# A change to a kernel

A Trainium2 kernel in Tile. Each change is traced through the code before it is run; then its result is given, and at the end why.

## The inputs

From the reference program:

~~~python
D_MODEL = 2048
BATCH = 1
SEQ = 256
DEPTH = 1
D_CONV = D_MODEL // 2
CONV_GROUPS = 16
CONV_WIDTH = 3
D_ATTN = D_MODEL - D_CONV
N_HEADS = 8
HEAD_DIM = D_ATTN // N_HEADS
D_MIX = D_CONV + D_ATTN
D_IN = 4 * D_CONV + 4 * D_ATTN
MOBA_BLOCK = 256
MOBA_TOPK = 3
Q_CHUNK = 64
EPS = 1e-6
kernel_name = "hymba_conv_moba_hybrid"
_drawn_inputs = setup_inputs
def setup_inputs(seed: int = 0) -> dict:
    key = jax.random.key(seed)
    ks = jax.random.split(key, 9)
    x = jax.random.normal(ks[0], (BATCH, SEQ, D_MODEL), jnp.float32)
    norm_gain = 1.0 + 0.1 * jax.random.normal(ks[1], (DEPTH, D_MODEL), jnp.float32)
    w_in = jax.random.normal(ks[2], (DEPTH, D_MODEL, D_IN), jnp.float32) * D_MODEL ** -0.5
    conv_w = jax.random.normal(ks[3], (DEPTH, CONV_WIDTH, D_CONV), jnp.float32) * CONV_WIDTH ** -0.5
    q_norm_gain = 1.0 + 0.1 * jax.random.normal(ks[4], (DEPTH, HEAD_DIM), jnp.float32)
    k_norm_gain = 1.0 + 0.1 * jax.random.normal(ks[5], (DEPTH, HEAD_DIM), jnp.float32)
    conv_out_gain = 1.0 + 0.1 * jax.random.normal(ks[6], (DEPTH, D_CONV), jnp.float32)
    attn_out_gain = 1.0 + 0.1 * jax.random.normal(ks[7], (DEPTH, D_ATTN), jnp.float32)
    w_out = jax.random.normal(ks[8], (DEPTH, D_MIX, D_MODEL), jnp.float32) * D_MIX ** -0.5
    return {"x": x, "norm_gain": norm_gain, "w_in": w_in, "conv_w": conv_w,
            "q_norm_gain": q_norm_gain, "k_norm_gain": k_norm_gain,
            "conv_out_gain": conv_out_gain, "attn_out_gain": attn_out_gain, "w_out": w_out}
def setup_inputs(seed=0):
    import zlib
    import numpy as np
    out = dict(_drawn_inputs(seed))
    spreads = {}
    factors = {}
    for name, (base, spread) in spreads.items():
        noise = np.random.default_rng([zlib.crc32(name.encode()), seed]).standard_normal(out[name].shape)
        drawn = base * np.exp(spread * noise) if base else spread * noise
        out[name] = __import__('jax').numpy.asarray(drawn.astype(out[name].dtype))
    for name, factor in factors.items():
        out[name] = (out[name] * factor).astype(out[name].dtype)
    return out
~~~

## The kernel

This version passes the check below.

~~~python
from contextlib import ExitStack
import numpy as np
import concourse.bass as bass
import concourse.tile as tile
from concourse import mybir
from concourse._compat import with_exitstack
from concourse.masks import make_identity
F32 = mybir.dt.float32
FR = mybir.dt.float32r
BF16 = mybir.dt.bfloat16
AF = mybir.ActivationFunctionType
OP = mybir.AluOpType
AX = mybir.AxisListType
P = 128
SEQ = 256
NT = SEQ // P
DM = 2048
KT = DM // P
DG = 1024
CW = 512
HD = 128
NH = DG // HD
HPC = CW // HD
PK = 2
EPS = 1e-6
MASKED = -3.0e38
ORDER = (("q", 0, 8), ("k", 0, 10), ("v", 0, 12), ("q", 1, 9), ("k", 1, 11), ("v", 1, 13),
         ("za", 0, 14), ("za", 1, 15),
         ("h", 0, 0), ("c", 0, 4), ("b", 0, 2), ("z", 0, 6),
         ("h", 1, 1), ("c", 1, 5), ("b", 1, 3), ("z", 1, 7))
G_IN, G_Q, G_K, G_C, G_A = 0, 16, 17, 18, 26
NPAR = 34
LEAD = 3
NWARM = 8
@with_exitstack
def hybrid_layer(ctx: ExitStack, tc: tile.TileContext, xT, x, w_in, w_out, par, conv_w, out):
    nc = tc.nc
    cst = ctx.enter_context(tc.tile_pool(name="cst", bufs=1))
    wp = ctx.enter_context(tc.tile_pool(name="wp", bufs=LEAD + 2))
    tp = ctx.enter_context(tc.tile_pool(name="tp", bufs=1))
    ps = ctx.enter_context(tc.tile_pool(name="ps", bufs=4, space=bass.MemoryType.PSUM))
    ctx.enter_context(tc.manual_schedule())
    def t2k(shape=(P, CW)):
        return tp.tile(list(shape), F32, name="t2k", bufs=14)
    def aux():
        return ps.tile([P, CW], F32, name="aux")
    prm = cst.tile([P, NPAR], F32, name="prm")
    warm = cst.tile([P, CW], BF16, name="warm")
    nc.vector.memset(warm, 0.0)
    a = aux()
    for i in range(NWARM):
        nc.tensor.matmul(a, warm[:, :P], warm, start=i == 0, stop=i == NWARM - 1)
    spark = cst.tile([P, 1], F32, name="spark")
    nc.scalar.activation(spark, warm[:, :1], AF.Copy)
    neg_half = cst.tile([P, NT * HPC], F32, name="neg_half")
    nc.gpsimd.memset(neg_half, -0.5)
    ident = cst.tile([P, P], F32, name="ident")
    make_identity(nc, ident)
    msk = cst.tile([P, 3, P], F32, name="msk")
    nc.gpsimd.memset(msk, 0.0)
    for b in (0, 2):
        nc.gpsimd.affine_select(out=msk[:, b], in_=msk[:, b], compare_op=OP.is_ge, fill=MASKED, base=0,
                                pattern=[[-1, P]], channel_multiplier=1)
    todo = {}
    def at(slot, f, *args):
        todo.setdefault(slot, []).append((f, args))
    def rsqrt_mean(dst, ssq, n, count):
        ms = tp.tile([P, NT * HPC], F32, name="ms", bufs=4)
        nc.vector.tensor_scalar(ms[:, :n], ssq, 1.0 / count, EPS, op0=OP.mult, op1=OP.add)
        nc.gpsimd.tensor_tensor(dst, ms[:, :n], neg_half[:, :n], op=OP.pow)
    def sum_squares(dst, src):
        junk = tp.tile([P, CW], BF16, name="junk", bufs=2)
        nc.scalar.activation(junk, src, AF.Square, accum_out=dst)
    xh = cst.tile([P, KT, SEQ], FR, name="xh")
    xl = cst.tile([P, KT, SEQ], FR, name="xl")
    x_raw = {}
    def load_xT(k, n):
        if k % PK == 0:
            x_raw[k // PK] = t2k((P, PK, SEQ))
        nc.sync.dma_start(x_raw[k // PK][:, k % PK:k % PK + n], xT[:, k:k + n])
        if k == 0:
            nc.sync.dma_start(prm, par)
    def split_x(k):
        src, g = x_raw[k // PK][:, k % PK], prm[:, G_IN + k:G_IN + k + 1]
        nc.scalar.activation(xh[:, k], src, AF.Copy, scale=g)
        nc.vector.scalar_tensor_tensor(xl[:, k], src, g, xh[:, k].bitcast(F32), op0=OP.mult, op1=OP.subtract)
    rx = cst.tile([P, NT], F32, name="rx")
    ssq_x = cst.tile([P, NT, DM // CW], F32, name="ssq_x")
    def load_x(n, t):
        r = t2k()
        nc.sync.dma_start(r, x[t * P:(t + 1) * P, n * CW:(n + 1) * CW])
        return r
    def x_squares(n, t, r):
        sum_squares(ssq_x[:, t, n:n + 1], r)
    def group_rms(r, ssq, n):
        tot = tp.tile([P, NT], F32, name="tot", bufs=2)
        nc.vector.tensor_reduce(tot, ssq, axis=AX.X, op=OP.add)
        rsqrt_mean(r, tot, NT, n)
    qkT, v_sb, o_sb, sq, ssq_h, r_h, qn = {}, {}, {}, {}, {}, {}, {}
    den = cst.tile([P, NT, NH], F32, name="den")
    rden = cst.tile([P, NT, NH], F32, name="rden")
    scale = HD ** -0.5
    def head_squares(key, t, acc):
        sq[key, t] = tp.tile([P, HPC, HD], F32, name="sq", bufs=2)
        nc.scalar.activation(sq[key, t], acc, AF.Square)
    def head_rms(key):
        ssq_h[key] = tp.tile([P, NT, HPC], F32, name="ssq", bufs=2)
        for t in range(NT):
            nc.vector.tensor_reduce(ssq_h[key][:, t], sq.pop((key, t)), axis=AX.X, op=OP.add)
            nc.vector.tensor_scalar(ssq_h[key][:, t], ssq_h[key][:, t], rx[:, t:t + 1], rx[:, t:t + 1],
                                    op0=OP.mult, op1=OP.mult)
        r_h[key] = tp.tile([P, NT, HPC], F32, name="r", bufs=2)
        rsqrt_mean(r_h[key].rearrange("p t h -> p (t h)"), ssq_h[key].rearrange("p t h -> p (t h)"), NT * HPC, HD)
    def head_norm(key, t, acc):
        f = tp.tile([P, HPC], F32, name="f", bufs=2)
        nc.vector.tensor_scalar(f, r_h[key][:, t], rx[:, t:t + 1], None, op0=OP.mult)
        qn[key, t] = t2k((P, HPC, HD))
        nc.vector.tensor_mul(qn[key, t], acc.rearrange("p (h d) -> p h d", h=HPC),
                             f[:, :, None].to_broadcast([P, HPC, HD]))
    def head_transposes(key, t, col):
        a = aux()
        for i in range(HPC):
            nc.tensor.transpose(a[:, i * P:(i + 1) * P], qn[key, t][:, i], ident)
        if t == 0:
            qkT[key] = tp.tile([P, HPC, SEQ], F32, name="qkT", bufs=4)
        return a
    def head_transposed(key, t, col, a):
        nc.scalar.activation(qkT[key][:, :, t * P:(t + 1) * P], a.rearrange("d (h t) -> d h t", h=HPC), AF.Copy,
                             scale=prm[:, col:col + 1])
    def then(slot, f, g, *args):
        r = f(*args)
        at(slot, g, *args, r)
    sc, mx, pr, pT = {}, {}, {}, {}
    def scores(h):
        c, i = divmod(h, HPC)
        q, k = qkT["q", c], qkT["k", c]
        a = sc[h] = aux()
        nc.tensor.matmul(a[:, :P], q[:, i, :P], k[:, i, :P], start=True, stop=True)
        nc.tensor.matmul(a[:, P:3 * P], q[:, i, P:], k[:, i, :], start=True, stop=True)
    parts = ((0, slice(0, P)), (1, slice(P, 3 * P)))
    def mask(h):
        s = pr[h] = tp.tile([P, 3 * P], F32, name="s", bufs=3)
        mx[h] = tp.tile([P, NT], F32, name="mx", bufs=2)
        m = msk.rearrange("p b k -> p (b k)")
        for t, sl in parts:
            nc.vector.tensor_tensor_reduce(out=s[:, sl], in0=sc[h][:, sl], in1=m[:, sl], scale=-scale, scalar=3.0e38,
                                           op0=OP.add, op1=OP.min, accum_out=mx[h][:, t:t + 1])
    def exponent(h):
        p = tp.tile([P, 3 * P], F32, name="p", bufs=3)
        for t, sl in parts:
            nc.scalar.activation(p[:, sl], pr[h][:, sl], AF.Exp, scale=-1.0, bias=mx[h][:, t:t + 1],
                                 accum_out=den[:, t, h:h + 1])
        pr[h] = p
    def p_transposes(h):
        nc.vector.reciprocal(rden[:, :, h], den[:, :, h])
        a = pT[h] = aux()
        for b in range(3):
            nc.tensor.transpose(a[:, b * P:(b + 1) * P], pr[h][:, b * P:(b + 1) * P], ident)
    def p_transposed(h):
        a, pT[h] = pT[h], tp.tile([P, 3 * P], F32, name="pT", bufs=2)
        nc.scalar.activation(pT[h], a[:, :3 * P], AF.Copy)
    def attend(h):
        c, i = divmod(h, HPC)
        a = sc[h] = aux()
        v0, v1 = (v_sb[c, t][:, i * HD:(i + 1) * HD] for t in range(NT))
        nc.tensor.matmul(a[:, :HD], pT[h][:, :P], v0, start=True, stop=True)
        nc.tensor.matmul(a[:, HD:2 * HD], pT[h][:, P:2 * P], v0, start=True, stop=False)
        nc.tensor.matmul(a[:, HD:2 * HD], pT[h][:, 2 * P:], v1, start=False, stop=True)
    def attended(h):
        c, i = divmod(h, HPC)
        if i == 0:
            for t in range(NT):
                o_sb[c, t] = t2k((P, HPC, HD))
        for t in range(NT):
            nc.scalar.activation(o_sb[c, t][:, i], sc[h][:, t * HD:(t + 1) * HD], AF.Copy, scale=rden[:, t, h:h + 1])
    yh = cst.tile([P, KT, SEQ], FR, name="yh")
    yl = cst.tile([P, KT, SEQ], FR, name="yl")
    ssq_a = cst.tile([P, NT, 2], F32, name="ssq_a")
    ssq_c = cst.tile([P, NT, 2], F32, name="ssq_c")
    r_a = cst.tile([P, NT], F32, name="r_a")
    r_c = cst.tile([P, NT], F32, name="r_c")
    ys = {}
    def y_gate(key, r, t, o, z):
        y = ys[key, t] = t2k()
        nc.vector.scalar_tensor_tensor(y, o, r[:, t:t + 1], z, op0=OP.mult, op1=OP.mult)
    def y_transposes(key, b, kt, col):
        a = aux()
        for j in range(2):
            for t in range(NT):
                nc.tensor.transpose(a[:, (j * NT + t) * P:(j * NT + t + 1) * P],
                                    ys[key, t][:, (b + j) * P:(b + j + 1) * P], ident)
        return a
    def y_transposed(key, b, kt, col, a):
        for j in range(2):
            src, g = a[:, j * SEQ:(j + 1) * SEQ], prm[:, col + j:col + j + 1]
            nc.scalar.activation(yh[:, kt + j], src, AF.Copy, scale=g)
            nc.vector.scalar_tensor_tensor(yl[:, kt + j], src, g, yh[:, kt + j].bitcast(F32),
                                           op0=OP.mult, op1=OP.subtract)
    def y_out(slot, key, kt, col):
        for b in (0, 2):
            at(slot + b // 2, then, slot + b // 2 + 1, y_transposes, y_transposed, key, b, kt + b, col + b)
    def flat(o):
        return o.rearrange("p h d -> p (h d)")
    h_sb, u_sb, cv, yc, z_sb, cw, sh = {}, {}, {}, {}, {}, {}, {}
    def conv_weights(c):
        cw[c] = tp.tile([P, 3, CW], F32, name="cw", bufs=1)
        nc.gpsimd.dma_start(cw[c], conv_w[:, c * CW:(c + 1) * CW].partition_broadcast(P))
    def shift(c):
        for s in (1, 2):
            for t in range(NT):
                sh[c, s, t] = t2k()
            nc.vector.memset(sh[c, s, 0][:s], 0.0)
            nc.gpsimd.dma_start(sh[c, s, 1][:s], u_sb[c, 0][P - s:])
            for t in range(NT):
                nc.gpsimd.dma_start(sh[c, s, t][s:112 + s], u_sb[c, t][:112])
                nc.gpsimd.dma_start(sh[c, s, t][112 + s:], u_sb[c, t][112:P - s])
    def conv_now(c, t):
        cv[c, t] = t2k()
        nc.vector.tensor_mul(cv[c, t], u_sb[c, t], cw[c][:, 2])
    def conv_tap(c, t, s):
        nc.vector.tensor_mul(sh[c, s, t], sh[c, s, t], cw[c][:, 2 - s])
        nc.vector.tensor_add(cv[c, t], cv[c, t], sh[c, s, t])
    def scaled(dst, key, c, t, acc, func, tag="t2k"):
        d = dst[key] = t2k() if tag == "t2k" else tp.tile([P, CW], F32, name=tag, bufs=4)
        nc.scalar.activation(d, acc, func, scale=rx[:, t:t + 1])
    def gated(dst, c, t, acc, other):
        d = dst[c, t] = t2k()
        nc.vector.scalar_tensor_tensor(d, acc, rx[:, t:t + 1], other[c, t], op0=OP.mult, op1=OP.mult)
    def finish(name, c, accs, e):
        T = range(NT)
        if name in ("q", "k"):
            key, col = (name, c), G_Q if name == "q" else G_K
            for t in T:
                at(e + 1, head_squares, key, t, accs[t])
                at(e + 4 + t, head_norm, key, t, accs[t])
                at(e + 6 + t, then, e + 7 + t, head_transposes, head_transposed, key, t, col)
            at(e + 2, head_rms, key)
        elif name == "v":
            for t in T:
                at(e + 1, scaled, v_sb, (c, t), c, t, accs[t], AF.Copy, "v")
            for i in range(HPC):
                h, b = c * HPC + i, e + 2 + 2 * i
                for d, f in enumerate((scores, mask, exponent, p_transposes, p_transposed, attend, attended)):
                    at(b + d, f, h)
        elif name == "h":
            for t in T:
                at(e + 1, scaled, h_sb, (c, t), c, t, accs[t], AF.Copy)
        elif name == "za":
            for t in T:
                at(e + 1, scaled, z_sb, ("a", c, t), c, t, accs[t], AF.Silu)
        elif name == "z":
            for t in T:
                at(e + 1, scaled, z_sb, ("c", c, t), c, t, accs[t], AF.Silu)
                at(e + 2, lambda c=c, t=t: y_gate(("c", c), r_c, t, yc[c, t], z_sb["c", c, t])) if c else None
        elif name == "c":
            for t in T:
                at(e + 1, gated, u_sb, c, t, accs[t], h_sb)
                at(e + 2, conv_now, c, t)
                for s in (1, 2):
                    at(e + 3 + 2 * t + s, conv_tap, c, t, s)
            at(e + 2, shift, c)
        elif name == "b":
            for t in T:
                at(e + 1, gated, yc, c, t, accs[t], cv)
                at(e + 2, lambda c=c, t=t: sum_squares(ssq_c[:, t, c:c + 1], yc[c, t]))
    ends = {(name, c): (n + 1) * (KT // PK) - 1 for n, (name, c, _) in enumerate(ORDER)}
    half = KT // 2
    attn_ks, conv_ks = list(range(half, KT, PK)), list(range(0, half, PK))
    pieces = [(w_in[col], "x", n, k) for n, (_, _, col) in enumerate(ORDER) for k in range(0, KT, PK)]
    for n, ks in ((0, attn_ks), (1, attn_ks), (0, conv_ks), (1, conv_ks), (2, attn_ks + conv_ks),
                  (3, attn_ks + conv_ks)):
        pieces += [(w_out[n], "y", n, k) for k in ks]
    NX = len(ORDER) * (KT // PK)
    raws, ws = {}, {}
    def load(j):
        if j < len(pieces):
            src, _, _, k = pieces[j]
            raw = raws[j] = wp.tile([P, PK, CW], F32, name="raw")
            if j < SINGLE:
                for i in range(PK):
                    nc.sync.dma_start(raw[:, i:i + 1], src[:, k + i:k + i + 1])
                    load_xT(k + i, 1)
                return
            if j < KT // PK:
                load_xT(k, PK)
            nc.sync.dma_start(raw, src[:, k:k + PK])
    def split(j):
        if j < len(pieces):
            raw = raws.pop(j)
            wh = wp.tile([P, PK, CW], FR, name="wh")
            wl = wp.tile([P, PK, CW], FR, name="wl")
            ws[j] = (wh, wl)
            for i in range(PK):
                if j < SINGLE:
                    nc.scalar.activation(wh[:, i], raw[:, i], AF.Copy)
                    nc.vector.tensor_tensor(wl[:, i], raw[:, i], wh[:, i].bitcast(F32), op=OP.subtract)
                if j < KT // PK:
                    split_x(j * PK + i)
            if j >= SINGLE:
                nc.scalar.activation(wh, raw, AF.Copy)
                nc.vector.tensor_tensor(wl, raw, wh.bitcast(F32), op=OP.subtract)
    def products(accs, ah, al, k, w, i, first, last, toks=range(NT)):
        wh, wl = w
        for t in toks:
            sh, sl = (a[:, k, t * P:(t + 1) * P] for a in (ah, al))
            nc.tensor.matmul(accs[t], sh, wh[:, i], start=first, stop=False)
            nc.tensor.matmul(accs[t], sh, wl[:, i], start=False, stop=False)
            nc.tensor.matmul(accs[t], sl, wh[:, i], start=False, stop=last)
    res = {}
    def load_res(n):
        for t in range(NT):
            res[n, t] = load_x(n, t)
    def store(n, t, acc, eng):
        r = res[n, t]
        nc.vector.tensor_add(r, acc, r)
        eng.dma_start(out[t * P:(t + 1) * P, n * CW:(n + 1) * CW], r)
    LOADS = LEAD + 3
    SINGLE = 4
    for n in range(DM // CW):
        for t in range(NT):
            at(n + 1, then, n + 4, load_x, x_squares, n, t)
    at(8, group_rms, rx, ssq_x, DM)
    e = ends["za", 1]
    for c in range(2):
        for t in range(NT):
            at(max(ends["v", 1] + 18, e + 1), lambda c=c, t=t: sum_squares(ssq_a[:, t, c:c + 1], flat(o_sb[c, t])))
            at(e + 6 + c, lambda c=c, t=t: y_gate(("a", c), r_a, t, flat(o_sb[c, t]), z_sb["a", c, t]))
        y_out(e + 8 + 2 * c, ("a", c), half + c * HPC, G_A + c * HPC)
    at(e + 4, group_rms, r_a, ssq_a, DG)
    e = ends["b", 1]
    at(e + 3, group_rms, r_c, ssq_c, DG)
    for t in range(NT):
        at(e + 5, lambda t=t: y_gate(("c", 0), r_c, t, yc[0, t], z_sb["c", 0, t]))
    y_out(e + 6, ("c", 0), 0, G_C)
    y_out(ends["z", 1] + 3, ("c", 1), HPC, G_C + HPC)
    for j in range(LOADS):
        load(j)
    for j in range(LEAD):
        split(j)
    accs = {}
    for j, (_, what, n, k) in enumerate(pieces):
        load(j + LOADS)
        split(j + LEAD)
        key = what, n
        if key not in accs:
            accs[key] = [ps.tile([P, CW], F32, name="acc") for _ in range(NT)]
            if what == "y":
                at(j + 1, load_res, n)
        ah, al = (xh, xl) if what == "x" else (yh, yl)
        first, last = (0, KT - 1) if what == "x" else (half, half - 1)
        w, end = ws.pop(j), k + PK - 1 == last
        if j == len(pieces) - 1:
            for t in range(NT):
                for i in range(PK):
                    products(accs[key], ah, al, k + i, w, i, False, k + i == last, [t])
                store(n, t, accs[key][t], nc.sync)
        else:
            for i in range(PK):
                products(accs[key], ah, al, k + i, w, i, k + i == first, k + i == last)
            if end and what == "x":
                finish(*ORDER[n][:2], accs[key], j)
            elif end:
                for t in range(NT):
                    at(j + 1, store, n, t, accs[key][t], nc.gpsimd)
        if what == "x" and k == 0 and ORDER[n][0] == "h":
            at(j, conv_weights, ORDER[n][1])
        for f, args in todo.pop(j, ()):
            f(*args)
    assert not todo, sorted(todo)
def kernel(**inputs):
    import concourse.bacc as bacc
    from concourse.bass_utils import run_bass_kernel_spmd
    a = {n: np.asarray(v) for n, v in inputs.items()}
    x = np.ascontiguousarray(a["x"][0])
    def columns(w):
        return np.ascontiguousarray(w.reshape(KT, P, -1, CW).transpose(2, 1, 0, 3))
    def by_partition(v):
        return v.reshape(-1, P).T
    par = np.ascontiguousarray(np.concatenate(
        [by_partition(a[n][0]) for n in ("norm_gain", "q_norm_gain", "k_norm_gain", "conv_out_gain", "attn_out_gain")],
        axis=1))
    arrays = {
        "xT": np.ascontiguousarray(x.reshape(SEQ, KT, P).transpose(2, 1, 0)),
        "x": x,
        "w_in": columns(a["w_in"][0]),
        "w_out": columns(a["w_out"][0]),
        "par": par,
        "conv_w": np.ascontiguousarray(a["conv_w"][0]),
    }
    nc = bacc.Bacc("TRN2", target_bir_lowering=False, num_devices=1)
    args = [nc.dram_tensor(f"in_{n}_dram", v.shape, mybir.dt.from_np(v.dtype), kind="ExternalInput").ap()
            for n, v in arrays.items()]
    o = nc.dram_tensor("out_dram", (SEQ, DM), F32, kind="ExternalOutput").ap()
    with tile.TileContext(nc) as tc:
        hybrid_layer(tc, *args, o)
    r = run_bass_kernel_spmd(nc, [{f"in_{n}_dram": v for n, v in arrays.items()}], core_ids=[0])
    return r.results[0]["out_dram"].reshape(1, SEQ, DM)
~~~

## The check

Each version is built for the chip and then run in the instruction-level simulator with its race detector on. The run must end, and the outputs must be finite and agree with the reference within bounds. A version can fail by a data race, a semaphore race, a deadlock, NaN or inf, wrong values, a read of memory that it has not written, or a refusal by the build. The simulator fills memory that was never written with NaN and refuses most reads of bytes that still belong to an earlier tile. Tile gives a tile its slot at its first write; tiles of one tag take their slots in the order in which the code first writes them, while other ready work may be reordered; a deadlock over slots is found when the kernel is built.

## Change 1, to the kernel above

~~~diff
--- before.py
+++ after.py
@@ -21,29 +21,32 @@
 HD = 128
 NH = DG // HD
 HPC = CW // HD
-PK = 2
+GW = 2 * P
+NG = DG // GW
+GPT = GW // P
 EPS = 1e-6
 MASKED = -3.0e38
-ORDER = (("q", 0, 8), ("k", 0, 10), ("v", 0, 12), ("q", 1, 9), ("k", 1, 11), ("v", 1, 13),
-         ("za", 0, 14), ("za", 1, 15),
-         ("h", 0, 0), ("c", 0, 4), ("b", 0, 2), ("z", 0, 6),
-         ("h", 1, 1), ("c", 1, 5), ("b", 1, 3), ("z", 1, 7))
-G_IN, G_Q, G_K, G_C, G_A = 0, 16, 17, 18, 26
-NPAR = 34
+A_ORDER = [(name, c) for c in range(DG // CW) for name in "qkv"]
+B_ORDER = [("a", g) for g in range(NG)] + [(name, g) for g in range(NG) for name in "hcbz"]
+FIRST = {name: n * DG for n, name in enumerate("hbczqkva")}
+G_IN, G_Q, G_K, G_C, G_A, C_W = 0, 16, 17, 18, 26, 34
+NPAR = C_W + 3 * DG // P
 LEAD = 3
+LOADS = LEAD + 3
+SINGLE = 4
 NWARM = 8
 @with_exitstack
-def hybrid_layer(ctx: ExitStack, tc: tile.TileContext, xT, x, w_in, w_out, par, conv_w, out):
+def hybrid_layer(ctx: ExitStack, tc: tile.TileContext, xT, x, w_a, w_b, w_out, par, out):
     nc = tc.nc
     cst = ctx.enter_context(tc.tile_pool(name="cst", bufs=1))
     wp = ctx.enter_context(tc.tile_pool(name="wp", bufs=LEAD + 2))
     tp = ctx.enter_context(tc.tile_pool(name="tp", bufs=1))
-    ps = ctx.enter_context(tc.tile_pool(name="ps", bufs=4, space=bass.MemoryType.PSUM))
+    ps = ctx.enter_context(tc.tile_pool(name="ps", bufs=1, space=bass.MemoryType.PSUM))
     ctx.enter_context(tc.manual_schedule())
     def t2k(shape=(P, CW)):
-        return tp.tile(list(shape), F32, name="t2k", bufs=14)
+        return tp.tile(list(shape), F32, name="t2k", bufs=12)
     def aux():
-        return ps.tile([P, CW], F32, name="aux")
+        return ps.tile([P, CW], F32, name="aux", bufs=4)
     prm = cst.tile([P, NPAR], F32, name="prm")
     warm = cst.tile([P, CW], BF16, name="warm")
     nc.vector.memset(warm, 0.0)
@@ -54,6 +57,8 @@
     nc.scalar.activation(spark, warm[:, :1], AF.Copy)
     neg_half = cst.tile([P, NT * HPC], F32, name="neg_half")
     nc.gpsimd.memset(neg_half, -0.5)
+    ones = cst.tile([P, P], F32, name="ones")
+    nc.gpsimd.memset(ones, 1.0)
     ident = cst.tile([P, P], F32, name="ident")
     make_identity(nc, ident)
     msk = cst.tile([P, 3, P], F32, name="msk")
@@ -64,53 +69,72 @@
     todo = {}
     def at(slot, f, *args):
         todo.setdefault(slot, []).append((f, args))
-    def rsqrt_mean(dst, ssq, n, count):
-        ms = tp.tile([P, NT * HPC], F32, name="ms", bufs=4)
-        nc.vector.tensor_scalar(ms[:, :n], ssq, 1.0 / count, EPS, op0=OP.mult, op1=OP.add)
-        nc.gpsimd.tensor_tensor(dst, ms[:, :n], neg_half[:, :n], op=OP.pow)
-    def sum_squares(dst, src):
-        junk = tp.tile([P, CW], BF16, name="junk", bufs=2)
-        nc.scalar.activation(junk, src, AF.Square, accum_out=dst)
-    xh = cst.tile([P, KT, SEQ], FR, name="xh")
-    xl = cst.tile([P, KT, SEQ], FR, name="xl")
+    def then(slot, f, g, *args):
+        r = f(*args)
+        at(slot, g, *args, r)
+    def rsqrt(dst, ms):
+        nc.gpsimd.tensor_tensor(dst, ms, neg_half[:, :ms.shape[-1]], op=OP.pow)
+    sums = {}
+    def add_squares(key, src):
+        sq = tp.tile([P, CW], F32, name="sq", bufs=2)
+        nc.scalar.activation(sq, src, AF.Square)
+        if key not in sums:
+            s = sums[key] = cst.tile([P, SEQ], F32, name="sums_" + key)
+            nc.vector.tensor_add(s, sq[:, :SEQ], sq[:, SEQ:])
+        else:
+            for i in range(2):
+                nc.vector.tensor_add(sums[key], sums[key], sq[:, i * SEQ:(i + 1) * SEQ])
+    def token_sums(key):
+        a = aux()
+        for t in range(NT):
+            nc.tensor.matmul(a[:, t:t + 1], sums[key][:, t * P:(t + 1) * P], ones[:, :1], start=True, stop=True)
+        return a
+    xs = cst.tile([P, KT, 2, SEQ], FR, name="xs")
     x_raw = {}
     def load_xT(k, n):
-        if k % PK == 0:
-            x_raw[k // PK] = t2k((P, PK, SEQ))
-        nc.sync.dma_start(x_raw[k // PK][:, k % PK:k % PK + n], xT[:, k:k + n])
+        if k % 2 == 0:
+            x_raw[k // 2] = t2k((P, 2, SEQ))
+        nc.sync.dma_start(x_raw[k // 2][:, k % 2:k % 2 + n], xT[:, k:k + n])
         if k == 0:
             nc.sync.dma_start(prm, par)
     def split_x(k):
-        src, g = x_raw[k // PK][:, k % PK], prm[:, G_IN + k:G_IN + k + 1]
-        nc.scalar.activation(xh[:, k], src, AF.Copy, scale=g)
-        nc.vector.scalar_tensor_tensor(xl[:, k], src, g, xh[:, k].bitcast(F32), op0=OP.mult, op1=OP.subtract)
+        src, g = x_raw[k // 2][:, k % 2], prm[:, G_IN + k:G_IN + k + 1]
+        nc.scalar.activation(xs[:, k, 0], src, AF.Copy, scale=g)
+        nc.vector.scalar_tensor_tensor(xs[:, k, 1], src, g, xs[:, k, 0].bitcast(F32), op0=OP.mult, op1=OP.subtract)
     rx = cst.tile([P, NT], F32, name="rx")
-    ssq_x = cst.tile([P, NT, DM // CW], F32, name="ssq_x")
-    def load_x(n, t):
-        r = t2k()
-        nc.sync.dma_start(r, x[t * P:(t + 1) * P, n * CW:(n + 1) * CW])
-        return r
-    def x_squares(n, t, r):
-        sum_squares(ssq_x[:, t, n:n + 1], r)
-    def group_rms(r, ssq, n):
-        tot = tp.tile([P, NT], F32, name="tot", bufs=2)
-        nc.vector.tensor_reduce(tot, ssq, axis=AX.X, op=OP.add)
-        rsqrt_mean(r, tot, NT, n)
-    qkT, v_sb, o_sb, sq, ssq_h, r_h, qn = {}, {}, {}, {}, {}, {}, {}
-    den = cst.tile([P, NT, NH], F32, name="den")
-    rden = cst.tile([P, NT, NH], F32, name="rden")
+    rxb = cst.tile([P, SEQ], F32, name="rxb")
+    rx2b = cst.tile([P, SEQ], F32, name="rx2b")
+    def x_rms(a):
+        ms = tp.tile([P, NT], F32, name="ms_x", bufs=1)
+        nc.vector.tensor_scalar(ms, a[:, :NT], 1.0 / DM, EPS, op0=OP.mult, op1=OP.add)
+        rsqrt(rx, ms)
+    def x_diagonal():
+        d = t2k((P, SEQ))
+        for t in range(NT):
+            nc.vector.tensor_scalar(d[:, t * P:(t + 1) * P], ident, rx[:, t:t + 1], None, op0=OP.mult)
+        return d
+    def x_rows(d):
+        a = aux()
+        nc.tensor.matmul(a[:, :SEQ], ones, d, start=True, stop=True)
+        return a
+    def x_rowed(a):
+        nc.scalar.activation(rxb, a[:, :SEQ], AF.Copy)
+        nc.scalar.activation(rx2b, a[:, :SEQ], AF.Square)
+    qkT, v_sb, sq, ssq_h, r_h, qn = {}, {}, {}, {}, {}, {}
+    oT = cst.tile([P, NH, SEQ], F32, name="oT")
     scale = HD ** -0.5
     def head_squares(key, t, acc):
         sq[key, t] = tp.tile([P, HPC, HD], F32, name="sq", bufs=2)
         nc.scalar.activation(sq[key, t], acc, AF.Square)
     def head_rms(key):
-        ssq_h[key] = tp.tile([P, NT, HPC], F32, name="ssq", bufs=2)
+        ssq = tp.tile([P, NT, HPC], F32, name="ssq", bufs=2)
         for t in range(NT):
-            nc.vector.tensor_reduce(ssq_h[key][:, t], sq.pop((key, t)), axis=AX.X, op=OP.add)
-            nc.vector.tensor_scalar(ssq_h[key][:, t], ssq_h[key][:, t], rx[:, t:t + 1], rx[:, t:t + 1],
-                                    op0=OP.mult, op1=OP.mult)
+            nc.vector.tensor_reduce(ssq[:, t], sq.pop((key, t)), axis=AX.X, op=OP.add)
+            nc.vector.tensor_scalar(ssq[:, t], ssq[:, t], rx[:, t:t + 1], rx[:, t:t + 1], op0=OP.mult, op1=OP.mult)
         r_h[key] = tp.tile([P, NT, HPC], F32, name="r", bufs=2)
-        rsqrt_mean(r_h[key].rearrange("p t h -> p (t h)"), ssq_h[key].rearrange("p t h -> p (t h)"), NT * HPC, HD)
+        ms = tp.tile([P, NT * HPC], F32, name="ms", bufs=2)
+        nc.vector.tensor_scalar(ms, ssq.rearrange("p t h -> p (t h)"), 1.0 / HD, EPS, op0=OP.mult, op1=OP.add)
+        rsqrt(r_h[key].rearrange("p t h -> p (t h)"), ms)
     def head_norm(key, t, acc):
         f = tp.tile([P, HPC], F32, name="f", bufs=2)
         nc.vector.tensor_scalar(f, r_h[key][:, t], rx[:, t:t + 1], None, op0=OP.mult)
@@ -127,10 +151,7 @@
     def head_transposed(key, t, col, a):
         nc.scalar.activation(qkT[key][:, :, t * P:(t + 1) * P], a.rearrange("d (h t) -> d h t", h=HPC), AF.Copy,
                              scale=prm[:, col:col + 1])
-    def then(slot, f, g, *args):
-        r = f(*args)
-        at(slot, g, *args, r)
-    sc, mx, pr, pT = {}, {}, {}, {}
+    sc, mx, pr, pT, den = {}, {}, {}, {}, {}
     def scores(h):
         c, i = divmod(h, HPC)
         q, k = qkT["q", c], qkT["k", c]
@@ -147,12 +168,17 @@
                                            op0=OP.add, op1=OP.min, accum_out=mx[h][:, t:t + 1])
     def exponent(h):
         p = tp.tile([P, 3 * P], F32, name="p", bufs=3)
+        den[h] = tp.tile([P, NT], F32, name="den", bufs=2)
         for t, sl in parts:
             nc.scalar.activation(p[:, sl], pr[h][:, sl], AF.Exp, scale=-1.0, bias=mx[h][:, t:t + 1],
-                                 accum_out=den[:, t, h:h + 1])
+                                 accum_out=den[h][:, t:t + 1])
         pr[h] = p
+    def normalize(h):
+        rden = tp.tile([P, NT], F32, name="rden", bufs=2)
+        nc.vector.reciprocal(rden, den[h])
+        for t, sl in parts:
+            nc.vector.tensor_scalar(pr[h][:, sl], pr[h][:, sl], rden[:, t:t + 1], None, op0=OP.mult)
     def p_transposes(h):
-        nc.vector.reciprocal(rden[:, :, h], den[:, :, h])
         a = pT[h] = aux()
         for b in range(3):
             nc.tensor.transpose(a[:, b * P:(b + 1) * P], pr[h][:, b * P:(b + 1) * P], ident)
@@ -163,207 +189,227 @@
         c, i = divmod(h, HPC)
         a = sc[h] = aux()
         v0, v1 = (v_sb[c, t][:, i * HD:(i + 1) * HD] for t in range(NT))
-        nc.tensor.matmul(a[:, :HD], pT[h][:, :P], v0, start=True, stop=True)
-        nc.tensor.matmul(a[:, HD:2 * HD], pT[h][:, P:2 * P], v0, start=True, stop=False)
-        nc.tensor.matmul(a[:, HD:2 * HD], pT[h][:, 2 * P:], v1, start=False, stop=True)
+        nc.tensor.matmul(a[:, :SEQ], v0, pT[h][:, :SEQ], start=True, stop=False)
+        nc.tensor.matmul(a[:, P:SEQ], v1, pT[h][:, SEQ:], start=False, stop=True)
     def attended(h):
-        c, i = divmod(h, HPC)
-        if i == 0:
-            for t in range(NT):
-                o_sb[c, t] = t2k((P, HPC, HD))
-        for t in range(NT):
-            nc.scalar.activation(o_sb[c, t][:, i], sc[h][:, t * HD:(t + 1) * HD], AF.Copy, scale=rden[:, t, h:h + 1])
+        nc.scalar.activation(oT[:, h], sc[h][:, :SEQ], AF.Copy)
     yh = cst.tile([P, KT, SEQ], FR, name="yh")
     yl = cst.tile([P, KT, SEQ], FR, name="yl")
-    ssq_a = cst.tile([P, NT, 2], F32, name="ssq_a")
-    ssq_c = cst.tile([P, NT, 2], F32, name="ssq_c")
+    def split_y(y, kt, col):
+        for i in range(GPT):
+            src, g = y[:, i], prm[:, col + i:col + i + 1]
+            nc.scalar.activation(yh[:, kt + i], src, AF.Copy, scale=g)
+            nc.vector.scalar_tensor_tensor(yl[:, kt + i], src, g, yh[:, kt + i].bitcast(F32),
+                                           op0=OP.mult, op1=OP.subtract)
     r_a = cst.tile([P, NT], F32, name="r_a")
     r_c = cst.tile([P, NT], F32, name="r_c")
-    ys = {}
-    def y_gate(key, r, t, o, z):
-        y = ys[key, t] = t2k()
-        nc.vector.scalar_tensor_tensor(y, o, r[:, t:t + 1], z, op0=OP.mult, op1=OP.mult)
-    def y_transposes(key, b, kt, col):
-        a = aux()
-        for j in range(2):
-            for t in range(NT):
-                nc.tensor.transpose(a[:, (j * NT + t) * P:(j * NT + t + 1) * P],
-                                    ys[key, t][:, (b + j) * P:(b + j + 1) * P], ident)
-        return a
-    def y_transposed(key, b, kt, col, a):
-        for j in range(2):
-            src, g = a[:, j * SEQ:(j + 1) * SEQ], prm[:, col + j:col + j + 1]
-            nc.scalar.activation(yh[:, kt + j], src, AF.Copy, scale=g)
-            nc.vector.scalar_tensor_tensor(yl[:, kt + j], src, g, yh[:, kt + j].bitcast(F32),
-                                           op0=OP.mult, op1=OP.subtract)
-    def y_out(slot, key, kt, col):
-        for b in (0, 2):
-            at(slot + b // 2, then, slot + b // 2 + 1, y_transposes, y_transposed, key, b, kt + b, col + b)
-    def flat(o):
-        return o.rearrange("p h d -> p (h d)")
-    h_sb, u_sb, cv, yc, z_sb, cw, sh = {}, {}, {}, {}, {}, {}, {}
-    def conv_weights(c):
-        cw[c] = tp.tile([P, 3, CW], F32, name="cw", bufs=1)
-        nc.gpsimd.dma_start(cw[c], conv_w[:, c * CW:(c + 1) * CW].partition_broadcast(P))
-    def shift(c):
-        for s in (1, 2):
-            for t in range(NT):
-                sh[c, s, t] = t2k()
-            nc.vector.memset(sh[c, s, 0][:s], 0.0)
-            nc.gpsimd.dma_start(sh[c, s, 1][:s], u_sb[c, 0][P - s:])
-            for t in range(NT):
-                nc.gpsimd.dma_start(sh[c, s, t][s:112 + s], u_sb[c, t][:112])
-                nc.gpsimd.dma_start(sh[c, s, t][112 + s:], u_sb[c, t][112:P - s])
-    def conv_now(c, t):
-        cv[c, t] = t2k()
-        nc.vector.tensor_mul(cv[c, t], u_sb[c, t], cw[c][:, 2])
-    def conv_tap(c, t, s):
-        nc.vector.tensor_mul(sh[c, s, t], sh[c, s, t], cw[c][:, 2 - s])
-        nc.vector.tensor_add(cv[c, t], cv[c, t], sh[c, s, t])
-    def scaled(dst, key, c, t, acc, func, tag="t2k"):
-        d = dst[key] = t2k() if tag == "t2k" else tp.tile([P, CW], F32, name=tag, bufs=4)
-        nc.scalar.activation(d, acc, func, scale=rx[:, t:t + 1])
-    def gated(dst, c, t, acc, other):
-        d = dst[c, t] = t2k()
-        nc.vector.scalar_tensor_tensor(d, acc, rx[:, t:t + 1], other[c, t], op0=OP.mult, op1=OP.mult)
-    def finish(name, c, accs, e):
-        T = range(NT)
-        if name in ("q", "k"):
-            key, col = (name, c), G_Q if name == "q" else G_K
-            for t in T:
-                at(e + 1, head_squares, key, t, accs[t])
-                at(e + 4 + t, head_norm, key, t, accs[t])
-                at(e + 6 + t, then, e + 7 + t, head_transposes, head_transposed, key, t, col)
-            at(e + 2, head_rms, key)
-        elif name == "v":
-            for t in T:
-                at(e + 1, scaled, v_sb, (c, t), c, t, accs[t], AF.Copy, "v")
-            for i in range(HPC):
-                h, b = c * HPC + i, e + 2 + 2 * i
-                for d, f in enumerate((scores, mask, exponent, p_transposes, p_transposed, attend, attended)):
-                    at(b + d, f, h)
+    def a_rms(a):
+        ms = tp.tile([P, NT], F32, name="ms_a", bufs=1)
+        nc.vector.tensor_scalar(ms, a[:, :NT], 1.0 / DG, EPS, op0=OP.mult, op1=OP.add)
+        rsqrt(r_a, ms)
+    def c_rms(a):
+        ms = tp.tile([P, NT], F32, name="ms_c", bufs=1)
+        nc.vector.tensor_mul(ms, a[:, :NT], rx)
+        nc.vector.tensor_mul(ms, ms, rx)
+        nc.vector.tensor_scalar(ms, ms, 1.0 / DG, EPS, op0=OP.mult, op1=OP.add)
+        rsqrt(r_c, ms)
+    def c_rms2():
+        nc.vector.tensor_mul(r_c, r_c, rx)
+    h_sb, u_sb, cv, yc, z_sb = {}, {}, {}, {}, {}
+    def by_channel(rows):
+        return rows[:, None, :].to_broadcast([P, GPT, SEQ])
+    def added(acc):
+        d = t2k((P, GPT, SEQ))
+        nc.scalar.activation(d, acc[:, :, SEQ:], AF.Copy)
+        nc.vector.tensor_add(d, acc[:, :, :SEQ], d)
+        return d
+    def h_done(g, acc):
+        h_sb[g] = added(acc)
+    def h_scaled(g):
+        nc.vector.tensor_mul(h_sb[g], h_sb[g], by_channel(rx2b))
+    def c_done(g, acc):
+        u_sb[g] = added(acc)
+        nc.vector.tensor_mul(u_sb[g], u_sb[g], h_sb[g])
+    def conv(g):
+        cv[g] = t2k((P, GPT, SEQ))
+        for i in range(GPT):
+            w = [prm[:, C_W + tap * (DG // P) + g * GPT + i:][:, :1] for tap in range(3)]
+            nc.scalar.activation(cv[g][:, i], u_sb[g][:, i], AF.Copy, scale=w[2])
+            for s in (1, 2):
+                d = cv[g][:, i, s:]
+                nc.vector.scalar_tensor_tensor(d, u_sb[g][:, i, :SEQ - s], w[2 - s], d, op0=OP.mult, op1=OP.add)
+    def b_done(g, acc):
+        yc[g] = added(acc)
+        nc.vector.tensor_mul(yc[g], yc[g], cv[g])
+    def z_done(g, acc):
+        z_sb[g] = added(acc)
+        nc.vector.tensor_mul(z_sb[g], z_sb[g], by_channel(rxb))
+    def z_silu(g):
+        nc.scalar.activation(z_sb[g], z_sb[g], AF.Silu)
+    def z_gate(g, o, kt, col):
+        y = z_sb[g]
+        nc.vector.tensor_mul(y, y, o)
+        split_y(y, kt + g * GPT, col + g * GPT)
+    def v_done(c, t, acc):
+        v_sb[c, t] = tp.tile([P, CW], F32, name="v", bufs=4)
+        nc.scalar.activation(v_sb[c, t], acc, AF.Copy, scale=rx[:, t:t + 1])
+    def finish_a(name, c, acc, e):
+        key, col = (name, c), G_Q if name == "q" else G_K
+        late = X_RMS if (name, c) == A_ORDER[0] else 0
+        for t in range(NT):
+            if name == "v":
+                at(e + 1, v_done, c, t, acc[:, t])
+            else:
+                at(e + 1, head_squares, key, t, acc[:, t])
+                at(max(e + 4, late + 2) + t, head_norm, key, t, acc[:, t])
+                at(max(e + 6, late + 4) + t, then, max(e + 7, late + 5) + t, head_transposes, head_transposed, key, t, col)
+        if name != "v":
+            at(max(e + 2, late + 1), head_rms, key)
+            return
+        for i in range(HPC):
+            h, b = c * HPC + i, e + 2 + 2 * i
+            for d, f in enumerate((scores, mask, exponent, normalize, p_transposes, p_transposed, attend, attended)):
+                at(b + d, f, h)
+    def finish_b(name, g, acc, e):
+        if name == "a":
+            at(e + 1, z_done, g, acc)
+            at(e + 2, z_silu, g)
+            at(A_DONE + 2 * g, lambda: z_gate(g, oT[:, g * GPT:(g + 1) * GPT], KT // 2, G_A))
         elif name == "h":
-            for t in T:
-                at(e + 1, scaled, h_sb, (c, t), c, t, accs[t], AF.Copy)
-        elif name == "za":
-            for t in T:
-                at(e + 1, scaled, z_sb, ("a", c, t), c, t, accs[t], AF.Silu)
-        elif name == "z":
-            for t in T:
-                at(e + 1, scaled, z_sb, ("c", c, t), c, t, accs[t], AF.Silu)
-                at(e + 2, lambda c=c, t=t: y_gate(("c", c), r_c, t, yc[c, t], z_sb["c", c, t])) if c else None
+            at(e + 1, h_done, g, acc)
+            at(e + 2, h_scaled, g)
         elif name == "c":
-            for t in T:
-                at(e + 1, gated, u_sb, c, t, accs[t], h_sb)
-                at(e + 2, conv_now, c, t)
-                for s in (1, 2):
-                    at(e + 3 + 2 * t + s, conv_tap, c, t, s)
-            at(e + 2, shift, c)
+            at(e + 1, c_done, g, acc)
+            at(e + 2, conv, g)
         elif name == "b":
-            for t in T:
-                at(e + 1, gated, yc, c, t, accs[t], cv)
-                at(e + 2, lambda c=c, t=t: sum_squares(ssq_c[:, t, c:c + 1], yc[c, t]))
-    ends = {(name, c): (n + 1) * (KT // PK) - 1 for n, (name, c, _) in enumerate(ORDER)}
-    half = KT // 2
-    attn_ks, conv_ks = list(range(half, KT, PK)), list(range(0, half, PK))
-    pieces = [(w_in[col], "x", n, k) for n, (_, _, col) in enumerate(ORDER) for k in range(0, KT, PK)]
-    for n, ks in ((0, attn_ks), (1, attn_ks), (0, conv_ks), (1, conv_ks), (2, attn_ks + conv_ks),
-                  (3, attn_ks + conv_ks)):
-        pieces += [(w_out[n], "y", n, k) for k in ks]
-    NX = len(ORDER) * (KT // PK)
+            at(e + 1, b_done, g, acc)
+            at(e + 2, lambda: add_squares("c", yc[g]))
+        else:
+            at(e + 1, z_done, g, acc)
+            at(e + 2, z_silu, g)
+            at(e + 3, lambda: z_gate(g, yc[g], 0, G_C))
+    units = [("A", n, w_a[n], KT) for n in range(len(A_ORDER))] + [("B", n, w_b[n], KT) for n in range(len(B_ORDER))]
+    units += [("Y", (n, k), w_out[n, :, k:k + KT // 2], KT // 2) for k in (KT // 2, 0) for n in range(DM // CW)]
+    pieces = []
+    for kind, n, w, kts in units:
+        pk, cols = (4, GW) if kind == "B" else (2, CW)
+        pieces += [(kind, n, w[:, k:k + pk], k, k + pk == kts, pk, cols) for k in range(0, kts, pk)]
     raws, ws = {}, {}
     def load(j):
-        if j < len(pieces):
-            src, _, _, k = pieces[j]
-            raw = raws[j] = wp.tile([P, PK, CW], F32, name="raw")
-            if j < SINGLE:
-                for i in range(PK):
-                    nc.sync.dma_start(raw[:, i:i + 1], src[:, k + i:k + i + 1])
-                    load_xT(k + i, 1)
-                return
-            if j < KT // PK:
-                load_xT(k, PK)
-            nc.sync.dma_start(raw, src[:, k:k + PK])
+        if j >= len(pieces):
+            return
+        _, _, src, _, _, pk, cols = pieces[j]
+        raw = raws[j] = wp.tile([P, pk, cols], F32, name="raw")
+        if j < SINGLE:
+            for i in range(2):
+                nc.sync.dma_start(raw[:, i:i + 1], src[:, i:i + 1])
+                load_xT(2 * j + i, 1)
+            return
+        if j < KT // 2:
+            load_xT(2 * j, 2)
+        nc.sync.dma_start(raw, src)
     def split(j):
-        if j < len(pieces):
-            raw = raws.pop(j)
-            wh = wp.tile([P, PK, CW], FR, name="wh")
-            wl = wp.tile([P, PK, CW], FR, name="wl")
-            ws[j] = (wh, wl)
-            for i in range(PK):
-                if j < SINGLE:
-                    nc.scalar.activation(wh[:, i], raw[:, i], AF.Copy)
-                    nc.vector.tensor_tensor(wl[:, i], raw[:, i], wh[:, i].bitcast(F32), op=OP.subtract)
-                if j < KT // PK:
-                    split_x(j * PK + i)
-            if j >= SINGLE:
-                nc.scalar.activation(wh, raw, AF.Copy)
-                nc.vector.tensor_tensor(wl, raw, wh.bitcast(F32), op=OP.subtract)
-    def products(accs, ah, al, k, w, i, first, last, toks=range(NT)):
-        wh, wl = w
-        for t in toks:
-            sh, sl = (a[:, k, t * P:(t + 1) * P] for a in (ah, al))
-            nc.tensor.matmul(accs[t], sh, wh[:, i], start=first, stop=False)
-            nc.tensor.matmul(accs[t], sh, wl[:, i], start=False, stop=False)
-            nc.tensor.matmul(accs[t], sl, wh[:, i], start=False, stop=last)
+        if j >= len(pieces):
+            return
+        raw = raws.pop(j)
+        wh = wp.tile(list(raw.shape), FR, name="wh")
+        wl = wp.tile(list(raw.shape), FR, name="wl")
+        ws[j] = (wh, wl)
+        if j < SINGLE:
+            for i in range(2):
+                nc.scalar.activation(wh[:, i], raw[:, i], AF.Copy)
+                nc.vector.tensor_tensor(wl[:, i], raw[:, i], wh[:, i].bitcast(F32), op=OP.subtract)
+                split_x(2 * j + i)
+            return
+        if j < KT // 2:
+            for i in range(2):
+                split_x(2 * j + i)
+        nc.scalar.activation(wh, raw, AF.Copy)
+        nc.vector.tensor_tensor(wl, raw, wh.bitcast(F32), op=OP.subtract)
+    def by_token(acc, sh, sl, w, i, first, last, cols=slice(0, CW)):
+        wh, wl = (a[:, i, cols] for a in w)
+        nc.tensor.matmul(acc, sh, wh, start=first, stop=False)
+        nc.tensor.matmul(acc, sh, wl, start=False, stop=False)
+        nc.tensor.matmul(acc, sl, wh, start=False, stop=last)
+    def by_chan(acc, k, w, i, first, last):
+        for b in range(GPT):
+            wh, wl = (a[:, i, b * P:(b + 1) * P] for a in w)
+            nc.tensor.matmul(acc[:, b], wh, xs[:, k].rearrange("p s t -> p (s t)"), start=first, stop=False)
+            nc.tensor.matmul(acc[:, b, :SEQ], wl, xs[:, k, 0], start=False, stop=last)
     res = {}
     def load_res(n):
         for t in range(NT):
-            res[n, t] = load_x(n, t)
-    def store(n, t, acc, eng):
-        r = res[n, t]
-        nc.vector.tensor_add(r, acc, r)
-        eng.dma_start(out[t * P:(t + 1) * P, n * CW:(n + 1) * CW], r)
-    LOADS = LEAD + 3
-    SINGLE = 4
-    for n in range(DM // CW):
-        for t in range(NT):
-            at(n + 1, then, n + 4, load_x, x_squares, n, t)
-    at(8, group_rms, rx, ssq_x, DM)
-    e = ends["za", 1]
-    for c in range(2):
-        for t in range(NT):
-            at(max(ends["v", 1] + 18, e + 1), lambda c=c, t=t: sum_squares(ssq_a[:, t, c:c + 1], flat(o_sb[c, t])))
-            at(e + 6 + c, lambda c=c, t=t: y_gate(("a", c), r_a, t, flat(o_sb[c, t]), z_sb["a", c, t]))
-        y_out(e + 8 + 2 * c, ("a", c), half + c * HPC, G_A + c * HPC)
-    at(e + 4, group_rms, r_a, ssq_a, DG)
-    e = ends["b", 1]
-    at(e + 3, group_rms, r_c, ssq_c, DG)
-    for t in range(NT):
-        at(e + 5, lambda t=t: y_gate(("c", 0), r_c, t, yc[0, t], z_sb["c", 0, t]))
-    y_out(e + 6, ("c", 0), 0, G_C)
-    y_out(ends["z", 1] + 3, ("c", 1), HPC, G_C + HPC)
+            r = res[n, t] = t2k()
+            nc.sync.dma_start(r, x[t * P:(t + 1) * P, n * CW:(n + 1) * CW])
+    def gather(n, t, acc, r, cols=slice(0, CW)):
+        d = res[n, t][:, cols]
+        nc.vector.scalar_tensor_tensor(d, acc, r[:, t:t + 1], d, op0=OP.mult, op1=OP.add)
+    def store(n, t, eng, cols=slice(0, CW)):
+        eng.dma_start(out[t * P:(t + 1) * P, n * CW + cols.start:n * CW + cols.stop], res[n, t][:, cols])
+    ends = {}
+    for j, (kind, n, _, _, last, _, _) in enumerate(pieces):
+        if last:
+            ends[kind, n] = j
+    for j in range(KT // 2):
+        at(j + 1, lambda j=j: add_squares("x", x_raw[j]))
+    X_RMS = KT // 2 + 3
+    at(X_RMS - 1, then, X_RMS, lambda: token_sums("x"), x_rms)
+    e = ends["A", 1]
+    at(e, then, e + 8, x_diagonal, lambda d: at(e + 9, x_rowed, x_rows(d)))
+    A_DONE = max(ends["A", len(A_ORDER) - 1] + 18, ends["B", NG - 1] + 3)
+    for g in range(NG):
+        at(ends["A", len(A_ORDER) - 1] + 12 + 2 * g, lambda g=g: add_squares("a", oT[:, g * GPT:(g + 1) * GPT]))
+    at(A_DONE + 4, then, A_DONE + 5, lambda: token_sums("a"), a_rms)
+    e = ends["B", len(B_ORDER) - 2]
+    at(e + 4, then, e + 5, lambda: token_sums("c"), c_rms)
+    at(e + 7, c_rms2)
     for j in range(LOADS):
         load(j)
     for j in range(LEAD):
         split(j)
-    accs = {}
-    for j, (_, what, n, k) in enumerate(pieces):
+    acc = None
+    for j, (kind, n, _, k, last, pk, _) in enumerate(pieces):
         load(j + LOADS)
         split(j + LEAD)
-        key = what, n
-        if key not in accs:
-            accs[key] = [ps.tile([P, CW], F32, name="acc") for _ in range(NT)]
-            if what == "y":
-                at(j + 1, load_res, n)
-        ah, al = (xh, xl) if what == "x" else (yh, yl)
-        first, last = (0, KT - 1) if what == "x" else (half, half - 1)
-        w, end = ws.pop(j), k + PK - 1 == last
-        if j == len(pieces) - 1:
-            for t in range(NT):
-                for i in range(PK):
-                    products(accs[key], ah, al, k + i, w, i, False, k + i == last, [t])
-                store(n, t, accs[key][t], nc.sync)
+        if k == 0:
+            acc = ps.tile([P, 2, CW], F32, name="acc", bufs=2)
+        w = ws.pop(j)
+        if kind == "B":
+            for i in range(pk):
+                by_chan(acc, k + i, w, i, k + i == 0, last and i == pk - 1)
+            if last:
+                finish_b(*B_ORDER[n], acc, j)
+        elif kind == "A":
+            for i in range(pk):
+                for t in range(NT):
+                    tok = slice(t * P, (t + 1) * P)
+                    by_token(acc[:, t], xs[:, k + i, 0, tok], xs[:, k + i, 1, tok], w, i, k + i == 0,
+                             last and i == pk - 1)
+            if last:
+                finish_a(*A_ORDER[n], acc, j)
         else:
-            for i in range(PK):
-                products(accs[key], ah, al, k + i, w, i, k + i == first, k + i == last)
-            if end and what == "x":
-                finish(*ORDER[n][:2], accs[key], j)
-            elif end:
+            n, k0 = n
+            tail = k0 == 0 and n == DM // CW - 1
+            if tail and k == 0:
+                acc = {(t, c): aux() for t in range(NT) for c in range(1 + t)}
+            if k0 and k == 0:
+                at(j, load_res, n)
+            if not tail:
+                order = [(i, t, slice(0, CW), acc[:, t]) for i in range(pk) for t in range(NT)]
+            else:
+                order = [(i, t, slice(c * CW // (1 + t), (c + 1) * CW // (1 + t)), acc[t, c][:, :CW // (1 + t)])
+                         for t, c in acc for i in range(pk)]
+            for i, t, c, ac in order:
+                tok = slice(t * P, (t + 1) * P)
+                by_token(ac, yh[:, k0 + k + i, tok], yl[:, k0 + k + i, tok], w, i, k + i == 0, last and i == pk - 1, c)
+                if tail and last and i == pk - 1:
+                    gather(n, t, ac, r_c, c)
+                    store(n, t, nc.sync, c)
+            if last and not tail:
                 for t in range(NT):
-                    at(j + 1, store, n, t, accs[key][t], nc.gpsimd)
-        if what == "x" and k == 0 and ORDER[n][0] == "h":
-            at(j, conv_weights, ORDER[n][1])
+                    at(j + 1, gather, n, t, acc[:, t], r_a if k0 else r_c)
+                    if not k0:
+                        at(j + 1, store, n, t, nc.gpsimd)
         for f, args in todo.pop(j, ()):
             f(*args)
     assert not todo, sorted(todo)
@@ -372,20 +418,21 @@
     from concourse.bass_utils import run_bass_kernel_spmd
     a = {n: np.asarray(v) for n, v in inputs.items()}
     x = np.ascontiguousarray(a["x"][0])
-    def columns(w):
-        return np.ascontiguousarray(w.reshape(KT, P, -1, CW).transpose(2, 1, 0, 3))
+    def columns(w, firsts, width):
+        w = w.reshape(KT, P, -1)
+        return np.ascontiguousarray(np.stack([w[:, :, f:f + width].transpose(1, 0, 2) for f in firsts]))
     def by_partition(v):
         return v.reshape(-1, P).T
     par = np.ascontiguousarray(np.concatenate(
-        [by_partition(a[n][0]) for n in ("norm_gain", "q_norm_gain", "k_norm_gain", "conv_out_gain", "attn_out_gain")],
-        axis=1))
+        [by_partition(a[n][0]) for n in ("norm_gain", "q_norm_gain", "k_norm_gain", "conv_out_gain", "attn_out_gain")]
+        + [by_partition(a["conv_w"][0, tap]) for tap in range(3)], axis=1))
     arrays = {
         "xT": np.ascontiguousarray(x.reshape(SEQ, KT, P).transpose(2, 1, 0)),
         "x": x,
-        "w_in": columns(a["w_in"][0]),
-        "w_out": columns(a["w_out"][0]),
+        "w_a": columns(a["w_in"][0], [FIRST[name] + c * CW for name, c in A_ORDER], CW),
+        "w_b": columns(a["w_in"][0], [FIRST[name] + g * GW for name, g in B_ORDER], GW),
+        "w_out": columns(a["w_out"][0], range(0, DM, CW), CW),
         "par": par,
-        "conv_w": np.ascontiguousarray(a["conv_w"][0]),
     }
     nc = bacc.Bacc("TRN2", target_bir_lowering=False, num_devices=1)
     args = [nc.dram_tensor(f"in_{n}_dram", v.shape, mybir.dt.from_np(v.dtype), kind="ExternalInput").ap()
~~~

### Trace

1. Hunks in order:
 - Constants: `PK`, `ORDER` go; `GW = 256`, `NG = 4`, `GPT = 2`, `A_ORDER` (6), `B_ORDER` (20); `prm` grows to 58 columns.
 - Pools: `t2k` 14 to 12 slots; `aux` 4 one-bank slots; `acc` becomes [P,2,512], 2 slots.
 - New `ones`; `add_squares`/`token_sums` (tags `sq`, `sums_*`); `xs` replaces `xh`/`xl`.
 - `rxb`, `rx2b` are new, made by `x_diagonal`, `x_rows`, `x_rowed`.
 - Attention: `normalize` added, `attend` transposed into `oT`.
 - Convolution goes channel-major, without shift DMAs; gates and `split_y` rewritten.
 - `units`/`pieces`, `load`, `split`, `by_token`, `by_chan`, `gather`, `store`, slot table and tail rewritten.
 - Host: `w_a`, `w_b`, `par` with conv taps.

2. PSUM space: `acc` is 2 × 4 KiB = 4 banks and `aux` is 4 × 2 KiB = 4 banks. That is exactly 8 banks, and it fits.

3. SBUF in bytes per partition.
 - `wp`: 15 × 4096 = 61440.
 - `tp`: t2k 24576, sq 4096, qkT 16384, v 8192, s and p 9216, pT 3072, small tiles about 544; sum 66080.
 - `cst`: xs 32768, yh and yl 32768, oT 8192, sums 3072, rxb and rx2b 2048, msk 1536, warm 1024, ident and ones 1024, prm 256, small tiles about 160; sum 82848.
 - Total 210368, against the about 208 KiB that the Trainium skill's SBUF page gives as usable. It fits by about 2.5 KB.

4. Pieces and slots. A: 6 units × 8 = 48 pieces, ends 7, 15, 23, 31, 39, 47. B: 20 units × 4 = 80, unit n ends at 51 + 4n, the last at 127. Y: 8 units × 4 = 32, pieces 128 to 159.

5. Do the `acc` slots turn over in time? q0 is written at pieces 0–7 and its last reader `head_norm` is at `max(e + 4, late + 2) + t` = 13, 14. v0 first writes at 16. k0 is read until 20, and q1 starts at 24. B units are read at e + 1, and the unit that reuses the slot starts at e + 5. This closes.

6. `by_chan`, bank b: `wh` against 512 columns with `start=first`, then `wl` adds into `[:SEQ]` with start False. One start per bank on the first piece, so the PSUM rule holds. In `attend`, `a[:, :SEQ]` starts and `a[:, P:SEQ]` accumulates on its second half. Stop flags differ per column, but the PSUM page of the Trainium skill says `last_mm` has no observable effect on the hardware. The two `token_sums` matmuls start in one bank on disjoint columns; a start clears bits, not data, and neither accumulates later. All close.

7. `sq` has 2 slots for two users. `add_squares("x")` runs in slots 1–8. In slot 8 it was registered before `head_squares`, so q0's two tiles come after it and are held until `head_rms` at 12. No other `sq` tile is first written between. k0's come at 16. The "a" sums are at 59, 61, 63, 65, after k1's rms at 41. Closed.

8. `rx`: `token_sums("x")` at `X_RMS - 1` = 10, `x_rms` at 11, first use in `head_rms` at 12. Written before read.

9. Who writes `rxb` and `rx2b`, and when? Only `x_rowed`. The lines are:
 `e = ends["A", 1]`
 `at(e, then, e + 8, x_diagonal, lambda d: at(e + 9, x_rowed, x_rows(d)))`
 The arguments `e` and `e + 8` are evaluated at once: 15 and 23. The body of the lambda is not. At slot 15 `then` calls `x_diagonal` and files the lambda for slot 23 with `d`. At slot 23 the lambda runs and reads `e` from the enclosing function.

10. What is `e` then? The setup, before the main loop, goes on to `e = ends["B", len(B_ORDER) - 2]`, unit B 18, that is ("b", 3), ending at 51 + 72 = 123. `finish_a` and `finish_b` have their own parameter `e`, so they do not rebind it. The lambda does not bind it with `e=e`, unlike `lambda j=j` and `lambda g=g` nearby. So at slot 23 `x_rows(d)` issues its matmul, and `x_rowed` is filed at 123 + 9 = 132, not 24.

11. Is 132 reached? Pieces run to 159, so the entry is popped and `assert not todo` stays silent. The build's Python loop does not expose the mistake.

12. First readers. B unit 0 is ("a", 0), ending at 51: `at(e + 1, z_done, g, acc)` runs at 52 and does `nc.vector.tensor_mul(z_sb[g], z_sb[g], by_channel(rxb))`. The first `h` unit, n = 4, ends at 67; `h_scaled` at 69 reads `rx2b`. Both precede slot 132 in program order. No memset or other write touches either tile. Dependencies are tracked from the code's order, so the later write cannot feed the earlier read; at most it waits behind the reads. The read is of a tile that has no contents, and a tile gets its slot only at its first write.

13. Second effect: the `aux` tile of `x_rows` stays live from 23 to 132, leaving three. Does that deadlock? Heads of v0 allocate at 25, 27, 29, 31 and later: at 31, scores(3), p_transposes(1), attend(0), three tiles, all read at 32. q1 transposes are at 37 and 38, with one attend at 37. v1 peaks at three likewise at 55. With slots taken from a free pool, three suffice; a strictly cyclic reuse would block, but the language describes a free pool. This is only a possible fault, and the unwritten read does not depend on it.

14. Remaining places.
 - `oT` heads 4–7 finish at 56, 58, 60, 62; their sums come at 63 and 65; `z_gate` starts at `A_DONE` = max(65, 66) = 66. Ordered.
 - r_a is made at 71, used from 132. `c_rms` is at 128 and `c_rms2` at 130; r_c is used from 148.
 - Tail: three `aux` tiles, of which the two for t = 1 use 256 columns each; the slices of `gather` and `store` agree.
 - GpSimd operands (`pow`, memset) are all in SBUF.
 - Convolution taps: columns 34 + tap·8 + channel tile, all below 58.

15. Weighing: the late-bound `e` puts the only write of `rxb`/`rx2b` 80 slots after the first read, on every schedule. The first failure met is the read of `rxb` by `z_done(0)` at slot 52, memory never written. NaN downstream would be the same fault seen later; the slot shortage of `aux` ranks below it. The forecast is a failure as a read of unwritten memory.

Verdict before the run: it reads memory that it has not written, or goes out of bounds (chance of passing: 3 in 100).

### Result

The version read memory that it had not written, or went out of bounds.

~~~text
RuntimeError: Attempt to read data for sbuf tensor rxb_102 (id: 15) accessed memory that's uninitialized
~~~

## Trying a fix

Steps 9, 10 and 12 found this fault: `rxb_102` in the message is tile `rxb`, whose writer is filed at 132, after the read at 52. Binding `e` in the lambda restores 24 and mends `rx2b` too; the other printed lambdas bind loop values or `finish_b` parameters.

~~~diff
--- before.py
+++ after.py
@@ -356,5 +356,5 @@
     at(X_RMS - 1, then, X_RMS, lambda: token_sums("x"), x_rms)
     e = ends["A", 1]
-    at(e, then, e + 8, x_diagonal, lambda d: at(e + 9, x_rowed, x_rows(d)))
+    at(e, then, e + 8, x_diagonal, lambda d, e=e: at(e + 9, x_rowed, x_rows(d)))
     A_DONE = max(ends["A", len(A_ORDER) - 1] + 18, ends["B", NG - 1] + 3)
     for g in range(NG):
~~~

`then` passes only `d`, so the default keeps `e` at 15, and `x_rowed` writes both tiles at 24, before 52 and 69. Slot 24 is still ahead when slot 23 files it. The `aux` tile now dies at 24, before `scores(0)` at 25, so pressure falls and no space is added. A hidden fault could remain in the convolution, gates or tail, which the stopped run may not have reached; their arithmetic and slot order appear sound, so a pass is likely. Chance of passing: 89 in 100.

The patched version passed the check.

The pass confirms that with `e=e` both tiles are written before they are read, and that no second fault stops the check; the patched version was not run on a chip. The patch cures the fault and gives up nothing of the change. The cause's "the other printed lambdas bind loop values or `finish_b` parameters" is false for the three `token_sums` lambdas, such as `lambda: token_sums("x")`: they capture no value that is rebound.

## Why change 1 failed

Python looks up a lambda's free name when the lambda runs, and Tile takes dependencies from traced order, so a write traced later cannot feed an earlier read. Before the change `e` was reassigned too, but its uses in `at(...)` were evaluated at once and no lambda read it.

A chip would be harmed (not run): by the code, whatever bytes `rxb` and `rx2b` held would scale the gates and `h`, and so reach the output.

The trace in hindsight. The forecast was right, and steps 10 and 12 decided it.

Step 15 is loose in one count: "the only write of `rxb`/`rx2b` 80 slots after the first read" holds for `rxb` (132 − 52), but `rx2b` is first read at 69, so its gap is 63.

Step 13 left open whether three free `aux` slots could deadlock, though by its count three suffice with the free pool that the language describes. The run got past the build to a read, so no such deadlock was found there. The patched version lacks this risk, because its `x_rows` tile is read at 24.

To carry over. When a change schedules work through deferred lambdas, check each captured name for a later rebinding in the same function, then compute the slot that it really yields and compare it with the first reader's slot.
